# A change to a kernel

A Trainium2 kernel in raw Bass. Each change is traced through the code before it is run; then its result is given, and at the end why.

## The inputs

From the reference program:

~~~python
D_MODEL = 1024
BATCH = 1
SEQ = 512
DEPTH = 2
CHUNK = 64
N_META = 16
HEAD_DIM = 64
N_Q_HEADS = D_MODEL // HEAD_DIM
N_KV_HEADS = N_Q_HEADS // 4
GROUP = N_Q_HEADS // N_KV_HEADS
WINDOW = 128
WINDOW_CHUNKS = WINDOW // CHUNK
CONV_CH = D_MODEL
CONV_K = 31
D_FF = ((8 * D_MODEL // 3 + 127) // 128) * 128
Q_W = N_Q_HEADS * HEAD_DIM
KV_W = N_KV_HEADS * HEAD_DIM
P_IN = 2 * CONV_CH + Q_W + 2 * KV_W + 2 * D_MODEL
EPS = 1e-6
NEG = -1e30
kernel_name = "hybrid_conformer_swa_sink_meta"
_drawn_inputs = setup_inputs
def setup_inputs(seed: int = 0) -> dict:
    key = jax.random.key(seed)
    ks = jax.random.split(key, 24)
    nrm = lambda k, shape, s: jax.random.normal(k, shape, jnp.float32) * s
    gain = lambda k, shape: 1.0 + nrm(k, shape, 0.05)
    return {
        "x": nrm(ks[0], (BATCH, SEQ, D_MODEL), 1.0),
        "meta_tokens": nrm(ks[1], (N_META, D_MODEL), 1.0),
        "ffn1_norm": gain(ks[2], (DEPTH, D_MODEL)),
        "ffn1_w_in": nrm(ks[3], (DEPTH, D_MODEL, 2 * D_FF), D_MODEL ** -0.5),
        "ffn1_w_out": nrm(ks[4], (DEPTH, D_FF, D_MODEL), D_FF ** -0.5),
        "mix_norm": gain(ks[5], (DEPTH, D_MODEL)),
        "w_in": nrm(ks[6], (DEPTH, D_MODEL, P_IN), D_MODEL ** -0.5),
        "gate_bias": nrm(ks[7], (DEPTH, 2 * D_MODEL), 0.02),
        "conv_w": nrm(ks[8], (DEPTH, CONV_K, CONV_CH), CONV_K ** -0.5),
        "conv_b": nrm(ks[9], (DEPTH, CONV_CH), 0.02),
        "conv_ln_g": gain(ks[10], (DEPTH, CONV_CH)),
        "conv_ln_b": nrm(ks[11], (DEPTH, CONV_CH), 0.02),
        "conv_w_out": nrm(ks[12], (DEPTH, CONV_CH, D_MODEL), CONV_CH ** -0.5),
        "q_norm": gain(ks[13], (DEPTH, HEAD_DIM)),
        "k_norm": gain(ks[14], (DEPTH, HEAD_DIM)),
        "attn_sinks": nrm(ks[15], (DEPTH, N_Q_HEADS), 0.5),
        "attn_w_out": nrm(ks[16], (DEPTH, Q_W, D_MODEL), Q_W ** -0.5),
        "w_out": nrm(ks[17], (DEPTH, D_MODEL, D_MODEL), D_MODEL ** -0.5),
        "ffn2_norm": gain(ks[18], (DEPTH, D_MODEL)),
        "ffn2_w_in": nrm(ks[19], (DEPTH, D_MODEL, 2 * D_FF), D_MODEL ** -0.5),
        "ffn2_w_out": nrm(ks[20], (DEPTH, D_FF, D_MODEL), D_FF ** -0.5),
    }
def setup_inputs(seed=0):
    import zlib
    import numpy as np
    out = dict(_drawn_inputs(seed))
    spreads = {}
    factors = {'gate_bias': 8.0,
     'conv_b': 3.191,
     'conv_ln_b': 6.589,
     'q_norm': 8.0,
     'k_norm': 8.0,
     'attn_sinks': 8.0}
    for name, (base, spread) in spreads.items():
        noise = np.random.default_rng([zlib.crc32(name.encode()), seed]).standard_normal(out[name].shape)
        drawn = base * np.exp(spread * noise) if base else spread * noise
        out[name] = __import__('jax').numpy.asarray(drawn.astype(out[name].dtype))
    for name, factor in factors.items():
        out[name] = (out[name] * factor).astype(out[name].dtype)
    return out
~~~

## The kernel

This version passes the check below. Parts that the changes do not touch are left out, as marked.

~~~python
from contextlib import ExitStack
import concourse.bass as bass
from concourse import mybir
F32, F32R = mybir.dt.float32, mybir.dt.float32r
ACT = mybir.ActivationFunctionType
ALU = mybir.AluOpType
AX = mybir.AxisListType
P = 128
DEPTH, D, SEQ, META = 2, 1024, 512, 16
CHUNK, HD, CONV_K = 64, 64, 31
FF = 2816
NT = META + SEQ
# ... lines 13 to 19 stand in the diff
PAD = CHUNK - META
WIN = 2 * CHUNK
NEG = -1e30
EPS = 1e-6
O_B, O_Q = D, 2 * D
O_K = O_Q + NQ * HD
O_V = O_K + NKV * HD
O_GA = O_V + NKV * HD
O_GB = O_GA + D
R_FFN1, R_MIX, R_FFN2, R_CB, R_LG, R_LB, R_GA, R_GB, R_CW = range(9)
ROWS = R_CW + CONV_K
TB_GATE, TB_CONV = R_GA * DEPTH, R_CW * DEPTH
A, B, GA, GB = "a", "b", "ga", "gb"
FILL = [
    [(A, 0), (B, 0), (A, 1), (B, 1), (A, 2), (B, 2), (A, 3), (B, 3)],
    [(GA, 0), (GB, 0), (GA, 1), (GB, 1), (A, 4), (B, 4), (A, 5), (B, 5)],
# ... lines 36 to 54 stand in the diff
T_IN2 = T_MO + KD
T_OUT2 = T_IN2 + 2 * KF
NOUT = T_OUT2 + KD
NPOS = 1 + NCH
SB = 3
# ... lines 60 to 64 left out
def tap_order():
    order, active, left = [], [0], {j: 0 for j in range(KD)}
    nxt = 1
    while active:
# ... lines 69 to 73 left out
        if nxt < KD and (len(order) >= TAPS[5] + TAPS[6] if nxt == 1 else len(active) < 2):
            active.append(nxt)
            nxt += 1
    return order
ORDER = tap_order()
STEP_OF = {tap: n + 1 for n, tap in enumerate(ORDER)}
def tok0(pos):
# ... lines 81 to 88 stand in the diff
        def sb(name, shape, dt=F32, at=ctx):
            return at.enter_context(nc.sbuf_tensor(name, shape, dt))
        def sem(name):
# ... lines 92 to 99 stand in the diff
        prm = sb("prm", [P, KD, DEPTH * ROWS])
        lp = sb("lp", [P, KD, ROWS])
        gnext = sb("gnext", [P, KD])
        qk = sb("qk", [HD, 4])
        gkq = sb("gkq", [HD, DEPTH])
# ... lines 105 to 112 left out
        eps1, eps64, halves = sb("eps1", [P, 1]), sb("eps64", [P, 1]), sb("halves", [P, 2])
        ffn = ExitStack()
        hh, hl = sb("hh", [P, KF, NT], F32R, ffn), sb("hl", [P, KF, NT], F32R, ffn)
# ... lines 116 to 118 left out
        ah, al = sb("ah", [P, KD, NT], F32R, mix), sb("al", [P, KD, NT], F32R, mix)
# ... lines 120 to 122 left out
        kn = sb("kn", [P, PAD + NT], at=mix)
# ... lines 124 to 132 left out
        mh, ml = sb("mh", [P, KD, NT], F32R, mix), sb("ml", [P, KD, NT], F32R, mix)
# ... lines 134 to 140 left out
        pov = ctx.enter_context(nc.psum_tensor("pov", [P, 512], F32))
# ... lines 142 to 153 left out
        def first(post):
# ... lines 155 to 157 left out
        def slot(s, post=False):
            return bank(po[:, 2 * s:2 * s + 2, :], post)
        def cols(ap, post=False):
# ... lines 161 to 163 left out
        def pieces(post):
            return [(0, META, SEQ)] if post else [(h, h * NH, NH) for h in range(2)]
        def two(ap):
# ... lines 167 to 175 stand in the diff
        par_in = sem("par_in")
        const_done, halves_done = sem("const_done"), sem("halves_done")
        gkq_done = sem("gkq_done")
        x_hi, x_sq, x_lo = sem("x_hi"), sem("x_sq"), sem("x_lo")
        acc_done = sem("acc_done")
        stat_ready, std_ready, rms_ready = sem("stat_ready"), sem("std_ready"), sem("rms_ready")
        silu_done, sr_done = sem("silu_done"), sem("sr_done")
        h_hi, h_lo = sem("h_hi"), sem("h_lo")
        lay = sem("lay")
        qsq_ready, ksq_ready = sem("qsq_ready"), sem("ksq_ready")
        qk_stat = sem("qk_stat")
        qstd_ready, kstd_ready, v_ready = sem("qstd_ready"), sem("kstd_ready"), sem("v_ready")
        qrms_ready, krms_ready, kn_ready = sem("qrms_ready"), sem("krms_ready"), sem("kn_ready")
        kn_dup = sem("kn_dup")
        tanh_done, u_ready = sem("tanh_done"), sem("u_ready")
        s_ready, mask_done, m_ready = sem("s_ready"), sem("mask_done"), sem("m_ready")
        max_step, neg_step = sem("max_step"), sem("neg_step")
        exp_done, p_ready = sem("exp_done"), sem("p_ready")
        tr_ready, pt_ready, pv_done = sem("tr_ready"), sem("pt_ready"), sem("pv_done")
        o_hi, o_lo = sem("o_hi"), sem("o_lo")
        conv_step = sem("conv_step")
        den_step, lay0 = sem("den_step"), sem("lay0")
        ln_acc, ln_mu, ln_d, ln_sq, ln_var = (sem(f"ln_{n}") for n in ("acc", "mu", "d", "sq", "var"))
        ln_std, ln_r, ln_y, ln_silu, ln_hi, ln_lo = (
            sem(f"ln_{n}") for n in ("std", "r", "y", "silu", "hi", "lo"))
        mg_sum, mg_hi, mg_lo = (sem(f"mg_{n}") for n in ("sum", "hi", "lo"))
        fin_out = sem("fin_out")
# ... lines 203 to 213 stand in the diff
            return l * 3 + which
        def lead(l):
            return 1 if l == LAST else 0
        def place(l, g, pos):
            if l == LAST:
# ... lines 219 to 222 left out
        def short(l, g, i):
            return l == LAST and (i < 2 or i > 2 and FILL[g][i - 3][0] in (GA, GB))
        @block.sync
# ... lines 226 to 329 stand in the diff
                xm = resid[:, bass.ds(m, 1), t:].rearrange("p k n -> p (k n)")
                func(xh[:, bass.ds(m, 1), t:].rearrange("p k n -> p (k n)"), xm, ACT.Identity,
                     scale=gain).then_inc(x_hi, 1)
                func(sq_of(which)[:, s, t:], xm, ACT.Square).then_inc(x_sq, 1)
            def sq_of(which):
                return sq_m if which == 2 else sq_f[:, :, :]
            def gain_of(row, m):
                if row is None:
                    return gnext[:, bass.ds(m, 1)]
                return lp[:, bass.ds(m, 1), row:row + 1].rearrange("p a b -> p (a b)")
            def std(l, which):
                act.wait_ge(stat_ready, norm(l, which) + 1)
# ... lines 342 to 391 stand in the diff
                if i == (lead(l) if b == 0 else 0):
                    act.wait_ge(m_ready, (l * GROUPS + g) * NBAT + b + 1)
                for h in range(2):
                    scale, bias = qrms[:, b * SB + i, h:h + 1], negm[:, i, h:h + 1]
# ... lines 396 to 400 left out
            def take_pt(l, g, pos):
# ... lines 402 to 408 left out
                func(ptm[:, :], ptr[0:MB, 2 * P:3 * P], ACT.Copy).then_inc(pt_ready, 1)
# ... lines 410 to 412 left out
            def take_o(l, g, b):
                act.wait_ge(pv_done, place(l, g, (b + 1) * SB) + 1)
                dst, src = o_view(ah[:, 2 * g:2 * g + 2, :], l, b)
                func(dst, src, ACT.Copy).then_inc(o_hi, 1)
            def head_std(l, g):
                act.wait_ge(qk_stat, l * GROUPS + g + 1)
                func(qstd[:, lead(l):, :], qss[:, lead(l):, :], ACT.Sqrt, bias=eps64[:, :]).then_inc(qstd_ready, 1)
                func(two(t0[0:HD, :]), pstat[0:HD, :, 0:NH], ACT.Sqrt, bias=eps1[0:HD, :],
                     scale=1.0 / HD).then_inc(kstd_ready, 1)
                func(vw[:, :, :], ptr[:, :].rearrange("p (c d) -> p c d", d=HD), ACT.Copy)
                func(vm[0:META, 0:HD], pov[0:META, 64:64 + HD], ACT.Copy)
                func(vm[:, HD:P], pov[0:MB, 128:128 + HD], ACT.Copy).then_inc(v_ready, 1)
            def fill_tanh(l, g, i):
                kind, j = FILL[g][i - 3]
                if kind == A:
                    return
                act.wait_ge(out_taken, tile(l, T_MIX) + g * GB_N + i + 3)
                if kind == B:
                    func(t1[:, :], t1[:, :], ACT.Tanh, scale=0.5).then_inc(tanh_done, 1)
                else:
                    buf, row = (ga, R_GA) if kind == GA else (gb, R_GB)
                    a = first(l == LAST)
                    func(buf[:, j, a:], buf[:, j, a:], ACT.Tanh, scale=0.5,
                         bias=lp[:, j, row:row + 1])
            def square_q(l, g, j):
                act.wait_ge(out_taken, tile(l, T_MIX) + g * GB_N + j + 3)
# ... lines 439 to 454 stand in the diff
                        take_pt(l, g - 1, 7)
                    if g == 0:
                        std(l, 1)
# ... lines 458 to 466 left out
                    act.wait_ge(out_taken, tile(l, T_MIX) + g * GB_N + 2 + 3)
                    func(t0[0:HD, :], kvp[0:HD, PAD:], ACT.Square).then_inc(ksq_ready, 1)
# ... lines 469 to 500 left out
                    fill_tanh(l, g, 10)
                g = GROUPS - 1
                for pos in (6, 7, 8):
# ... lines 504 to 510 stand in the diff
                a = first(post)
                for k in range(KD):
                    act.wait_ge(ln_d, l * KD + k + 1)
# ... lines 514 to 522 left out
                for k in range(KD):
# ... lines 524 to 527 left out
                    func(xh[:, k, a:], cv[:, k, a:], ACT.Copy).then_inc(ln_hi, 1)
                    if k in (2, 6):
                        block_hi(B_ATT + (7 if k == 2 else 8))
                block_hi(B_ATT + 9)
                for m in range(KD):
# ... lines 533 to 554 stand in the diff
                    if mid and k == (kt - 2 if before else kt // 2):
                        mid()
                    for w, v, end in ((wh, mh_, False), (wh, ml_, False), (wl, mh_, True)):
                        for h, t, width in pieces(post):
                            ins = mm(po[:, 2 * out_slot + h, 0:width], w[:, s, k, :],
                                     v[:, k, t:t + width],
                                     start=begin and k == 0 and w is wh and v is mh_,
                                     stop=last and k == kt - 1 and end, skip_group_check=True)
                if done:
                    ins.then_inc(blk_used, 1)
            def free(l, t):
                pe.wait_ge(out_taken, tile(l, t) + 1)
            def stat(l, which):
                acc = acc_m if which == 2 else acc_f[:, :]
                pe.wait_ge(acc_done, (norm(l, which) + 1) * (KD + 2))
                for h, t, width in pieces(drops(l, which)):
                    ins = mm(pstat[:, h, 0:width], ones[:, :], acc[:, t:t + width], start=True, stop=True)
                ins.then_inc(stat_ready, 1)
            def x_tile(l, which):
# ... lines 574 to 606 stand in the diff
            mm(ptr[:, 0:1], ident[:, :], ones[:, 0:1], start=True, stop=True).then_inc(pv_done, 1)
            def head_stats(l, g):
                pe.wait_ge(ksq_ready, l * GROUPS + g + 1)
                pe.wait_ge(qsq_ready, 2 * (l * GROUPS + g) + 2)
                pe.wait_ge(o_lo, (l * GROUPS + g) * NBAT + 1)
# ... lines 612 to 622 left out
            def scores(l, g, b):
                n = (l * GROUPS + g) * NBAT + b
                if b == 0:
                    pe.wait_ge(kn_dup, 16 * (l * GROUPS + g + 1))
# ... lines 627 to 639 left out
            def turn(l, g, pos):
# ... lines 641 to 653 left out
            def mix_values(l, g, pos):
# ... lines 655 to 662 left out
                dst = pov[:, 0:384].rearrange("p (j n) -> p j n", j=2)[:, :, off:off + w]
# ... lines 664 to 670 left out
            def mixer_in(l):
                for g in range(GROUPS):
                    T = lambda pos, gg=g: turn(l, gg, pos)
                    V = lambda pos, gg=g: mix_values(l, gg, pos)
                    S = lambda b, gg=g: scores(l, gg, b)
                    before = g - 1
                    def do(*steps):
                        return lambda: [f() for f in steps]
                    mids = {7: do(lambda: S(1)), 8: do(lambda: V(0), lambda: T(1)),
# ... lines 680 to 683 left out
                    if g:
                        mids[0] = do(lambda: V(6, before), lambda: T(7, before))
                        ends[0] = do(lambda: V(7, before), lambda: T(8, before))
                        mids[1] = do(lambda: V(8, before))
                    else:
                        mids[0] = do(lambda: stat(l, 1))
# ... lines 690 to 696 stand in the diff
            def attn_out_start(l):
                g = GROUPS - 1
                V = lambda pos: mix_values(l, g, pos)
# ... lines 700 to 713 stand in the diff
                ffn_out(l, 0, B_OUT1, T_OUT1)
                mixer_in(l)
                attn_out_start(l)
                def ln_sum(count, done):
                    pe.wait_ge(ln_acc, l * LN_SUMS + count)
                    for h, t, width in pieces(post):
                        ins = mm(pstat[:, h, 0:width], ones[:, :], acc_m[:, t:t + width],
                                 start=True, stop=True)
                    ins.then_inc(done, 1)
# ... lines 723 to 737 stand in the diff
        @block.vector
        def _(dve):
            tt, ts, stt = nc.vector.tensor_tensor, nc.vector.tensor_scalar, nc.vector.scalar_tensor_tensor
            flat = lambda ap: ap.rearrange("p k n -> p (k n)")
# ... lines 742 to 748 left out
            nc.vector.memset(sdif[:, :, :], 0.0).then_inc(out_taken, 2)
            nc.vector.memset(smax[:, :, :], 0.0).then_inc(o_lo, 1)
            dve.wait_ge(par_in, 48)
            tt(gkq[:, :], qk[:, 0:DEPTH], qk[:, DEPTH:], ALU.mult).then_inc(gkq_done, 1)
# ... lines 753 to 789 left out
            def ffn_in(l, f, n_in, t_in, which):
                rms_of(l, which)
                post = drops(l, which)
                a = first(post)
                def step(t):
                    n = (l * 2 + f) * KF + t
                    dve.wait_ge(rms_ready, norm(l, which) + 1)
                    ready(l, n_in + 2 * t)
                    tt(cols(t0[:, :], post), slot(0, post), cols(rms[:, :], post), ALU.mult).then_inc(out_taken, 1)
                    dve.wait_ge(silu_done, n + 1)
                    tt(t0[:, a:], t0[:, a:], rms[:, a:], ALU.mult).then_inc(sr_done, 1)
                    ready(l, n_in + 2 * t + 1)
                    dve.wait_ge(sr_done, n + 1)
                    tt(cols(t1[:, :], post), slot(1, post), cols(t0[:, :], post), ALU.mult).then_inc(out_taken, 1)
                    dve.wait_ge(h_hi, n + 1)
                    tt(at(hl, t, a), t1[:, a:], at(hh, t, a).bitcast(F32), ALU.subtract).then_inc(h_lo, 1)
                step(0)
                if which == 0:
                    layer_params(l)
                with dve.Fori(1, KF) as t:
                    step(t)
            def resid_out(l, n_out, per, t_out, which, row):
                lw, ww = (l, which) if which < 3 else (l + 1, 0)
                acc = acc_m if ww == 2 else acc_f[:, :]
                post = l == LAST and which > 1
                if lw < DEPTH:
                    nc.vector.memset(acc, 0.0).then_inc(acc_done, 2)
                with dve.Fori(0, KD // 2) as i:
                    for s in range(2):
                        m = 2 * i + s
                        ready(l, n_out + per * m + per - 1)
                        stt(cols(at(resid, m), post), slot(s, post), 0.5, cols(at(resid, m), post), ALU.mult, ALU.add)\
                            .then_inc(out_taken, 1)
                        if lw == DEPTH:
                            continue
                        gain = gnext[:, bass.ds(m, 1)] if row is None else flat(
                            lp[:, bass.ds(m, 1), row:row + 1])
                        x_lo_part(lw, ww, m, s, gain)
            def taps(l, begin, last):
                a = first(l == LAST)
                for j, k in ORDER[begin:last]:
                    u = ub[:, j % U_SLOTS, k + a:k + NT]
                    w = lp[:, j, R_CW + k:R_CW + k + 1]
                    if k == 0:
                        dve.wait_ge(u_ready, l * KD + j + 1)
                        ts(cv[:, j, a:], u, w, lp[:, j, R_CB:R_CB + 1], ALU.mult, ALU.add).then_inc(conv_step, 1)
                    else:
                        dve.wait_ge(conv_step, l * KD * CONV_K + STEP_OF[j, k - 1])
                        stt(cv[:, j, a:], u, w, cv[:, j, a:], ALU.mult, ALU.add).then_inc(conv_step, 1)
            def take(l, g, i):
                n = g * GB_N + i
                ready(l, B_MIX + n)
                if i < 2:
                    dst = qb[:, :, i]
                elif i == 2:
                    dst = kvp[:, PAD:]
                else:
                    kind, j = FILL[g][i - 3]
# ... lines 848 to 853 left out
                    dst = t1[:, :] if kind == B else (ga if kind == GA else gb)[:, j, :]
# ... lines 855 to 876 left out
            def row_max(l, g, b):
# ... lines 878 to 892 left out
                tt(negm[:, :, :], negm[:, :, :], ns, ALU.min).then_inc(neg_step, 1)
                dve.wait_ge(neg_step, n + 1)
                tt(sdif[:, :, :], negm[:, :, :], ns, ALU.subtract).then_inc(m_ready, 1)
            def norm_p(l, g, b):
                n = (l * GROUPS + g) * NBAT + b
                dve.wait_ge(exp_done, n + 1)
                tt(rden[:, :, :], psum[:, :, :], sexp[:, :, :], ALU.add).then_inc(den_step, 1)
# ... lines 900 to 907 left out
            def o_lo_part(l, g, b):
                dve.wait_ge(o_hi, (l * GROUPS + g) * NBAT + b + 1)
                a, z = o_from(l, b), tok0(b * SB + SB - 1) + CHUNK
# ... lines 911 to 924 stand in the diff
                nc.vector.memset(vm[:, :], 0.0)
                rms_of(l, 1)
                dve.wait_ge(rms_ready, norm(l, 1) + 1)
                tap, inputs = 0, 0
                for g in range(GROUPS):
                    for i in range(GB_N):
# ... lines 931 to 943 left out
                            row_max(l, g, 2)
                        if i == 10:
                            o_lo_part(l, g, 1)
# ... lines 947 to 957 stand in the diff
                            row_max(l, g, 1)
                        if i == 9:
                            norm_p(l, g, 2)
                post = l == LAST
                a = first(post)
                def take_att(m):
                    ready(l, B_ATT + m)
                    stt(cols(gb[:, m, :], post), cols(gb[:, m, :], post), 1.0, slot(m % 2, post), ALU.add, ALU.mult)\
                        .then_inc(out_taken, 1)
                late = len(ORDER) - tap
# ... lines 968 to 1001 left out
                for k in range(KD + 1):
                    if k < KD:
                        tt(cv[:, k, a:], cv[:, k, a:], rms[:, a:], ALU.mult).then_inc(ln_y, 1)
# ... lines 1005 to 1012 left out
                for m in range(KD):
# ... lines 1014 to 1016 left out
                    stt(cols(t1[:, :], post), cols(ga[:, m, :], post), 1.0, slot(m % 2, post), ALU.add, ALU.mult)\
                        .then_inc(out_taken, 1)
                    dve.wait_ge(out_taken, tile(l, T_CONV) + m + 3)
                    tt(t1[:, a:], t1[:, a:], gb[:, m, a:], ALU.add).then_inc(mg_sum, 1)
                    dve.wait_ge(mg_hi, l * KD + m + 1)
# ... lines 1022 to 1042 stand in the diff
    import concourse.bacc as bacc
    from concourse.bass_utils import run_bass_kernel_spmd
    nc = bacc.Bacc("TRN2", target_bir_lowering=False, num_devices=1)
    arrays, args = {}, []
    for name, a in laid_out(inputs).items():
        arrays[f"in_{name}"] = a
        args.append(nc.dram_tensor(f"in_{name}", a.shape, mybir.dt.from_np(a.dtype), kind="ExternalInput").ap())
# ... lines 1050 to 1053 left out
~~~

## The check

Each version is built for the chip and then run in the instruction-level simulator with its race detector on. The run must end, and the outputs must be finite and agree with the reference within bounds. A version can fail by a data race, a semaphore race, a deadlock, NaN or inf, wrong values, a read of memory that it has not written, or a refusal by the build. The simulator fills memory that was never written with NaN and refuses most reads of bytes that still belong to an earlier tile. The race detector takes semaphore waits and drains, with what follows from them, as order. Queue order serves between TensorE's matmuls and transposes, except in the row-tile case below; on another engine it does not order a compute instruction's write after an earlier compute instruction's read, whatever the distance. It also counts as data races, when nothing orders them, two engines on one PSUM bank and 32-partition quadrant, reads included; two matmuls from different row tiles of one tiling mode into one bank and quadrant; and two Pool instructions in which different Q7 cores both read or both write the same 16 partitions, the cores being counted from each operand's start partition. A wait on an engine's compute instruction covers its earlier compute instructions. Most reads of SBUF or PSUM bytes last written under another tensor's name are refused, padding included.

## Change 1, to the kernel above

~~~diff
--- before.py
+++ after.py
@@ -13,7 +13,8 @@
 NH = NT // 2
 LAST = DEPTH - 1
 KD, KF = D // P, FF // P
-KB = KF // 2
+OUT_K = ((0, KD), (KD, 2 * KD), (2 * KD, KF))
+SLOTS = 4
 NQ, NKV = D // HD, D // HD // 4
 GROUPS = NKV
 NCH = SEQ // CHUNK
@@ -36,19 +37,18 @@
     [(GA, 2), (GB, 2), (GA, 3), (GB, 3), (A, 6), (B, 6), (A, 7), (B, 7)],
     [(GA, 4), (GB, 4), (GA, 5), (GB, 5), (GA, 6), (GB, 6), (GA, 7), (GB, 7)],
 ]
-CONSTS = 4
+CONSTS = 5
 GB_N = 11
-LO_MIX = GROUPS * GB_N - 2
 TAPS = (9, 8, 7, 6, 7, 8, 3, 7, 4, 5, 8)
 LATE = 9
 U_SLOTS = 4
 LN_SUMS = 2 * KD - 1
-B_IN1, B_OUT1, B_MIX = 0, 2 * KF, 2 * KF + 2 * KD
+B_IN1, B_OUT1, B_MIX = 0, 2 * KF, 2 * KF + 3 * KD
 B_ATT = B_MIX + GROUPS * GB_N
 B_CONV, B_MO = B_ATT + KD, B_ATT + 2 * KD
 B_IN2 = B_MO + KD
 B_OUT2 = B_IN2 + 2 * KF
-NBLK = B_OUT2 + 2 * KD
+NBLK = B_OUT2 + 3 * KD
 T_IN1, T_OUT1, T_MIX = 0, 2 * KF, 2 * KF + KD
 T_ATT = T_MIX + GROUPS * GB_N
 T_CONV, T_MO = T_ATT + KD, T_ATT + 2 * KD
@@ -81,8 +81,33 @@
     return 0 if pos == 0 else META + CHUNK * (pos - 1)
 def npos(pos):
     return META if pos == 0 else CHUNK
-def build(nc, x, params, qk_gain, sinks, ffn1_w_in, ffn1_w_out, w_in, conv_w_out, attn_w_out, w_out,
-          ffn2_w_in, ffn2_w_out, out):
+def block_k(n):
+    for first in (B_OUT1, B_OUT2):
+        if first <= n < first + 3 * KD:
+            a, b = OUT_K[(n - first) % 3]
+            return b - a
+    return KD
+def block_source(n):
+    square = ((B_ATT, "attn_w_out"), (B_CONV, "conv_w_out"), (B_MO, "w_out"))
+    for first, name in ((B_IN1, "ffn1_w_in"), (B_IN2, "ffn2_w_in")):
+        if first <= n < first + 2 * KF:
+            t, up = divmod(n - first, 2)
+            return name, 0, ((t * P + up * FF, P),)
+    for first, name in ((B_OUT1, "ffn1_w_out"), (B_OUT2, "ffn2_w_out")):
+        if first <= n < first + 3 * KD:
+            m, piece = divmod(n - first, 3)
+            return name, OUT_K[piece][0], ((m * P, P),)
+    for first, name in square:
+        if first <= n < first + KD:
+            return name, 0, (((n - first) * P, P),)
+    g, i = divmod(n - B_MIX, GB_N)
+    if i < 2:
+        return "w_in", 0, ((O_Q + (2 * g + i) * P, P),)
+    if i == 2:
+        return "w_in", 0, ((O_K + HD * g, HD), (O_V + HD * g, HD))
+    kind, j = FILL[g][i - 3]
+    return "w_in", 0, (({A: 0, B: O_B, GA: O_GA, GB: O_GB}[kind] + j * P, P),)
+def build(nc, x, params, qk_gain, sinks, weights, weights6, out):
     rows = lambda w: w.rearrange("l (k p) n -> p l k n", p=P)
     ctx = ExitStack()
     with ctx:
@@ -92,8 +117,7 @@
             return ctx.enter_context(nc.semaphore(name))
         resid = sb("resid", [P, KD, NT])
         xh, xl = sb("xh", [P, KD, NT], F32R), sb("xl", [P, KD, NT], F32R)
-        raw = sb("raw", [P, 2, KB, P])
-        wh, wl = sb("wh", [P, 2, KB, P], F32R), sb("wl", [P, 2, KB, P], F32R)
+        wh, wl = sb("wh", [P, SLOTS, KD, P], F32R), sb("wl", [P, SLOTS, KD, P], F32R)
         rms = sb("rms", [P, NT])
         t0, t1 = sb("t0", [P, NT]), sb("t1", [P, NT])
         ident, ones = sb("ident", [P, P]), sb("ones", [P, P])
@@ -167,9 +191,9 @@
             return ap.rearrange("p (h n) -> p h n", h=2)
         def two1(ap):
             return ap.rearrange("p k (h n) -> p (k h) n", h=2)
-        raw_in = [sem("raw_in0"), sem("raw_in1")]
-        hi_done = sem("hi_done")
-        lo_done, lo_mix = sem("lo_done"), sem("lo_mix")
+        w_hi = [sem(f"w_hi{s}") for s in range(SLOTS)]
+        w_neg = sem("w_neg")
+        w_lo = [sem(f"w_lo{s}") for s in range(SLOTS)]
         blk_used = sem("blk_used")
         out_taken = sem("out_taken")
         x_in = [sem(f"x_in{k}") for k in range(KD)]
@@ -203,11 +227,8 @@
         block = ctx.enter_context(nc.Block())
         def blk(l, n):
             return l * NBLK + n
-        def wait_lo(eng, l, n, late):
-            if isinstance(n, int) and B_MIX + 2 <= n < B_ATT:
-                eng.wait_ge(lo_mix, l * LO_MIX + n - B_MIX - 1)
-            else:
-                eng.wait_ge(lo_done, blk(l, n) + 3 - LO_MIX * (l + late))
+        def turn_of(l, n, i=0):
+            return n % SLOTS, (l * NBLK + n) // SLOTS + i + 1
         def tile(l, n):
             return l * NOUT + n
         def norm(l, which):
@@ -226,104 +247,57 @@
         def _(sp):
             def load_x(k):
                 sp.dma_start(resid[:, k, :], x[:, k, :]).then_inc(x_in[k], 16)
-            def load_block(l, n, s, halves, late):
-                wait_lo(sp, l, n - 2, late)
-                for dst, src in halves:
-                    sp.dma_start(dst, src).then_inc(raw_in[s], 16)
-            def square(l, n, s, w, col, layer=None, late=False):
-                src = rows(w)
-                layer = l if layer is None else layer
-                load_block(l, n, s, [
-                    (raw[:, s, k:k + 4, :],
-                     src[:, bass.ds(layer, 1), k:k + 4, bass.ds(col, P)].rearrange("p l k n -> p (l k) n"))
-                    for k in (4, 0)], late)
-            def ffn_pair(l, layer, n_in, w_i, t, late=False):
-                square(l, n_in + 2 * t, 0, w_i, t * P, layer, late)
-                square(l, n_in + 2 * t + 1, 1, w_i, t * P + FF, layer, late)
-            def ffn_loads(l, n_in, n_out, w_i, w_o, start, late=False):
-                with sp.Fori(start, KF) as t:
-                    ffn_pair(l, l, n_in, w_i, t, late)
-                src = rows(w_o)
-                with sp.Fori(0, KD) as m:
-                    for s in range(2):
-                        load_block(l, n_out + 2 * m + s, s, [
-                            (raw[:, s, a:b, :],
-                             src[:, bass.ds(l, 1), s * KB + a:s * KB + b, bass.ds(m * P, P)]
-                             .rearrange("p l k n -> p (l k) n"))
-                            for a, b in ((0, 6), (6, KB))], late)
-            load_x(0)
-            load_x(1)
-            square(0, B_IN1, 0, ffn1_w_in, 0)
-            for k in range(2, KD):
+            for k in range(KD):
                 load_x(k)
-            square(0, B_IN1 + 1, 1, ffn1_w_in, FF)
             for l in range(DEPTH):
-                ffn_loads(l, B_IN1, B_OUT1, ffn1_w_in, ffn1_w_out, 1)
-                src = rows(w_in)
                 for g in range(GROUPS):
-                    for i in range(GB_N):
-                        n = B_MIX + g * GB_N + i
-                        if i == 2:
-                            load_block(l, n, n % 2, [
-                                (raw[:, n % 2, 0:KD, a:a + HD],
-                                 src[:, bass.ds(l, 1), :, c + HD * g:c + HD * g + HD]
-                                 .rearrange("p l k n -> p (l k) n"))
-                                for a, c in ((0, O_K), (HD, O_V))], False)
-                        else:
-                            if i < 2:
-                                col = O_Q + (2 * g + i) * P
-                            else:
-                                kind, j = FILL[g][i - 3]
-                                col = {A: 0, B: O_B, GA: O_GA, GB: O_GB}[kind] + j * P
-                            square(l, n, n % 2, w_in, col)
-                        if i == 7:
-                            sp.wait_ge(kn_ready, l * GROUPS + g + 1)
-                            sp.dma_start(kn[HD:P, PAD:], kn[0:HD, PAD:]).then_inc(kn_dup, 16)
-                for n0, w in ((B_ATT, attn_w_out), (B_CONV, conv_w_out), (B_MO, w_out)):
-                    if n0 == B_ATT:
-                        for s in range(2):
-                            square(l, n0 + s, s, w, s * P)
-                    with sp.Fori(n0 == B_ATT, KD // 2) as i:
-                        for s in range(2):
-                            square(l, n0 + 2 * i + s, s, w, i * 2 * P + s * P, late=True)
-                ffn_loads(l, B_IN2, B_OUT2, ffn2_w_in, ffn2_w_out, 0, True)
-                if l < LAST:
-                    ffn_pair(l + 1, l + 1, B_IN1, ffn1_w_in, 0)
+                    sp.wait_ge(kn_ready, l * GROUPS + g + 1)
+                    sp.dma_start(kn[HD:P, PAD:], kn[0:HD, PAD:]).then_inc(kn_dup, 16)
             for m in range(KD):
                 sp.wait_ge(out_taken, tile(LAST, T_OUT2) + m + 3)
                 sp.dma_start(out[:, m, :], resid[:, m, META:]).then_inc(fin_out, 16)
             sp.wait_ge(fin_out, 16 * KD)
         @block.gpsimd
         def _(pool):
-            nc.gpsimd.memset(eps64[:, :], HD * EPS).then_inc(lo_done, 2)
+            nc.gpsimd.memset(eps64[:, :], HD * EPS).then_inc(const_done, 1)
             nc.gpsimd.memset(ident[:, :], 0.0).then_inc(const_done, 1)
             nc.gpsimd.memset(ones[:, :], 1.0).then_inc(const_done, 1)
             nc.gpsimd.memset(eps1[:, :], EPS).then_inc(const_done, 1)
-            pool.wait_ge(const_done, 3)
+            pool.wait_ge(const_done, 4)
             nc.gpsimd.affine_select(out=ident[:, :], in_=ident[:, :], compare_op=ALU.not_equal, fill=1.0,
                                     base=0, pattern=[[-1, P]], channel_multiplier=1).then_inc(const_done, 1)
-            def lo(l, n, s, k):
-                pool.wait_ge(hi_done, blk(l, n) + 1)
-                nc.gpsimd.tensor_tensor(wl[:, s, 0:k, :], raw[:, s, 0:k, :],
-                                        wh[:, s, 0:k, :].bitcast(F32), ALU.subtract).then_inc(lo_done, 1)
+            source, counts = [], [0, 0]
             for l in range(DEPTH):
-                for n0, count, k in ((B_IN1, 2 * KF, KD), (B_OUT1, 2 * KD, KB),
-                                     (B_MIX, 2, KD), (B_ATT, B_IN2 - B_ATT, KD),
-                                     (B_IN2, 2 * KF, KD), (B_OUT2, 2 * KD, KB)):
-                    with pool.Fori(0, count // 2) as i:
-                        for s in range(2):
-                            lo(l, n0 + 2 * i + s, s, k)
+                for n in range(NBLK):
+                    six = block_k(n) != KD
+                    source.append((weights6 if six else weights)[counts[six], :, :, :])
+                    counts[six] += 1
+            total = DEPTH * NBLK
+            for n in range(total + 1):
+                if n < total:
+                    k = block_k(n % NBLK)
+                    if n >= SLOTS:
+                        pool.wait_ge(blk_used, n - SLOTS + 3)
+                    pool.dma_start(wh[:, n % SLOTS, 0:k, :], source[n]).then_inc(w_hi[n % SLOTS], 16)
+                if n:
+                    m = n - 1
+                    k = block_k(m % NBLK)
+                    pool.wait_ge(w_neg, m + 1)
+                    pool.dma_start(wl[:, m % SLOTS, 0:k, :], source[m], accum_op=ALU.add)\
+                        .then_inc(w_lo[m % SLOTS], 16)
         @block.scalar
         def _(act):
             func = nc.scalar.activation
             act.dma_start(prm[:, :, :], params).then_inc(par_in, 16)
             act.dma_start(qk[:, :], qk_gain).then_inc(par_in, 16)
             act.dma_start(sink[:, :, :, :], sinks).then_inc(par_in, 16)
-            def hi(l, half, s, k):
-                pair = l * (NBLK // 2) + half
-                act.wait_ge(raw_in[s], pair * 32 + 32)
-                act.wait_ge(blk_used, pair * 2 + s + 1)
-                func(wh[:, s, 0:k, :], raw[:, s, 0:k, :], ACT.Copy).then_inc(hi_done, 1)
+            def neg(l, n, i=0):
+                if isinstance(i, int) and l * NBLK + n >= DEPTH * NBLK:
+                    return
+                k = block_k(n % NBLK)
+                s, turn = turn_of(l, n, i)
+                act.wait_ge(w_hi[s], turn * 16)
+                func(wl[:, s, 0:k, :], wh[:, s, 0:k, :].bitcast(F32), ACT.Copy, scale=-1.0).then_inc(w_neg, 1)
             def x_parts(l, which, m, s, gain):
                 act.wait_ge(acc_done, norm(l, which) * (KD + 2) + m + 1)
                 t = first(drops(l, which))
@@ -342,50 +316,49 @@
                 post = drops(l, which)
                 func(cols(t0[:, :], post), bank(pstat, post), ACT.Sqrt, bias=eps1[:, :], scale=1.0 / D)\
                     .then_inc(std_ready, 1)
-            def ffn_in(l, half, f, n_in, t_in, which, nxt):
+            def ffn_in(l, f, n_in, t_in, which):
                 a = first(drops(l, which))
-                def step(t, begins, last):
-                    def hi_s(s):
-                        hi(l, nxt[0] // 2 if last else half + t + 1, s, nxt[1] if last else KD)
-                    if begins:
-                        std(l, which)
-                    hi_s(0)
-                    act.wait_ge(out_taken, tile(l, t_in) + 2 * t + 3)
+                def pair(i):
+                    for j in range(2):
+                        neg(l, n_in + 3 + 2 * j, i)
+                        act.wait_ge(out_taken, tile(l, t_in) + 4 * i + 2 * j + 3)
+                        func(t0[:, a:], t0[:, a:], ACT.Silu).then_inc(silu_done, 1)
+                        neg(l, n_in + 4 + 2 * j, i)
+                        act.wait_ge(out_taken, tile(l, t_in) + 4 * i + 2 * j + 4)
+                        func(hh[:, bass.ds(2 * i + j, 1), a:].rearrange("p k n -> p (k n)"), t1[:, a:], ACT.Copy)\
+                            .then_inc(h_hi, 1)
+                std(l, which)
+                last = KF // 2 - 1
+                with act.Fori(0, last) as i:
+                    pair(i)
+                n_in, i = n_in + 4 * last, 0
+                t_in += 4 * last
+                for j in range(2):
+                    neg(l, n_in + 3 + 2 * j)
+                    act.wait_ge(out_taken, tile(l, t_in) + 2 * j + 3)
                     func(t0[:, a:], t0[:, a:], ACT.Silu).then_inc(silu_done, 1)
-                    hi_s(1)
-                    act.wait_ge(out_taken, tile(l, t_in) + 2 * t + 4)
-                    func(hh[:, bass.ds(t, 1), a:].rearrange("p k n -> p (k n)"), t1[:, a:], ACT.Copy)\
-                        .then_inc(h_hi, 1)
-                step(0, True, False)
-                with act.Fori(1, KF - 1) as t:
-                    step(t, False, False)
-                step(KF - 1, False, True)
-            def resid_out(l, half, t_out, which, row, nxt):
+                    neg(l, n_in + 4 + 2 * j)
+                    act.wait_ge(out_taken, tile(l, t_in) + 2 * j + 4)
+                    func(hh[:, 2 * last + j, a:], t1[:, a:], ACT.Copy).then_inc(h_hi, 1)
+            def x_out(l, m, t_out, which, row):
                 lw, ww = (l, which) if which < 3 else (l + 1, 0)
-                def step(i, last):
-                    for j in range(2):
-                        m = 2 * i + j
-                        for s in range(2):
-                            if last and j:
-                                if nxt:
-                                    hi(l, nxt[0] // 2, s, nxt[1])
-                            else:
-                                hi(l, half + m + 1, s, KB)
-                        x_out(m, j)
-                def x_out(m, j):
-                    if lw == DEPTH:
-                        return
-                    act.wait_ge(out_taken, tile(l, t_out) + m + 3)
-                    x_parts(lw, ww, m, j, gain_of(row, m))
-                return step, x_out
+                if lw == DEPTH:
+                    return
+                act.wait_ge(out_taken, tile(l, t_out) + m + 3)
+                x_parts(lw, ww, m, m % 2, gain_of(row, m))
+            def ffn_out(l, n_out, t_out, which, row):
+                for m in range(KD):
+                    for p in range(3):
+                        neg(l, n_out + 3 * m + p + 3)
+                    x_out(l, m, t_out, which, row)
             act.wait_ge(const_done, CONSTS)
             func(negm[:, 0, 0:1], eps1[:, :], ACT.Copy).then_inc(pt_ready, 1)
             act.wait_ge(par_in, 48)
             for m in range(KD):
                 act.wait_ge(x_in[m], 16)
                 x_parts(0, 0, m, m % 2, prm[:, m, R_FFN1 * DEPTH:R_FFN1 * DEPTH + 1])
-                if m in (1, 5):
-                    hi(0, 0, m // 4, KD)
+                if m in (0, 3, 5):
+                    neg(0, (m + 1) // 2)
             def attn_exp(l, g, b, i):
                 if b == 0 and i < lead(l):
                     return
@@ -439,16 +412,12 @@
                 a = first(l == LAST)
                 func(qsq[:, a:, j], qb[:, a:, j], ACT.Square).then_inc(qsq_ready, 1)
             for l in range(DEPTH):
-                ffn_in(l, B_IN1 // 2, 0, B_IN1, T_IN1, 0, (B_OUT1, KB))
+                ffn_in(l, 0, B_IN1, T_IN1, 0)
                 act.wait_ge(lay, l + 1)
-                step, _ = resid_out(l, B_OUT1 // 2, T_OUT1, 1, R_MIX, (B_MIX, KD))
-                with act.Fori(0, KD // 2 - 1) as i:
-                    step(i, False)
-                step(KD // 2 - 1, True)
+                ffn_out(l, B_OUT1, T_OUT1, 1, R_MIX)
                 for g in range(GROUPS):
                     def h(i):
-                        n = B_MIX + g * GB_N + i + 2
-                        hi(l, n // 2, n % 2, KD)
+                        neg(l, B_MIX + g * GB_N + i + 3)
                     spill = g > 0
                     if spill:
                         take_pt(l, g - 1, 6)
@@ -504,7 +473,7 @@
                     take_pt(l, g, pos)
                 take_o(l, g, 2)
                 def block_hi(n):
-                    hi(l, n // 2, n % 2, KD)
+                    neg(l, n + 1)
                 block_hi(B_ATT + 2)
                 block_hi(B_ATT + 3)
                 post = l == LAST
@@ -533,22 +502,18 @@
                     block_hi(B_CONV + 2 + m)
                     act.wait_ge(mg_sum, l * KD + m + 1)
                     func(mh[:, m, a:], t1[:, a:], ACT.Copy).then_inc(mg_hi, 1)
-                _, x_out = resid_out(l, 0, T_MO, 2, R_FFN2, None)
-                with act.Fori(0, KD // 2) as i:
-                    for s in range(2):
-                        hi(l, (B_MO + 2) // 2 + i, s, KD)
-                        x_out(2 * i + s, s)
-                ffn_in(l, B_IN2 // 2, 1, B_IN2, T_IN2, 2, (B_OUT2, KB))
-                step, _ = resid_out(l, B_OUT2 // 2, T_OUT2, 3, None, (NBLK, KD) if l < LAST else None)
-                with act.Fori(0, KD // 2 - 1) as i:
-                    step(i, False)
-                step(KD // 2 - 1, True)
+                for m in range(KD):
+                    neg(l, B_MO + 3 + m)
+                    x_out(l, m, T_MO, 2, R_FFN2)
+                ffn_in(l, 1, B_IN2, T_IN2, 2)
+                ffn_out(l, B_OUT2, T_OUT2, 3, None)
         @block.tensor
         def _(pe):
             mm, tr = nc.tensor.matmul, nc.tensor.transpose
-            def products(l, n, s, out_slot, kt, mh_, ml_, begin=True, last=True, before=None, mid=None,
-                         k0=0, done=True, post=False, late=False):
-                wait_lo(pe, l, n, late)
+            def products(l, n, out_slot, kt, mh_, ml_, begin=True, last=True, before=None, mid=None,
+                         k0=0, done=True, post=False, i=0):
+                s, turn = turn_of(l, n, i)
+                pe.wait_ge(w_lo[s], turn * 16)
                 for k in range(k0, kt):
                     if before:
                         before(k)
@@ -574,33 +539,29 @@
                 return lambda k: pe.wait_ge(x_lo, norm(l, which) * KD + k + 1)
             def ffn_in(l, n_in, t_in, which):
                 post = drops(l, which)
-                def step(t, begins):
-                    free(l, t_in + 2 * t)
-                    outer = norm(l, which) == 0
-                    products(l, n_in + 2 * t, 0, 0, KD, xh, xl, before=x_tile(l, which) if begins else None,
-                             mid=(lambda: stat(l, which)) if begins and not outer else None, post=post,
-                             late=which == 2)
-                    if begins and outer:
-                        stat(l, which)
-                    free(l, t_in + 2 * t + 1)
-                    products(l, n_in + 2 * t + 1, 1, 1, KD, xh, xl, post=post, late=which == 2)
-                step(0, True)
-                with pe.Fori(1, KF) as t:
-                    step(t, False)
+                def pair(i, begins):
+                    for j in range(2):
+                        first_one = begins and j == 0
+                        outer = norm(l, which) == 0
+                        free(l, t_in + 4 * i + 2 * j)
+                        products(l, n_in + 2 * j, 0, KD, xh, xl, before=x_tile(l, which) if first_one else None,
+                                 mid=(lambda: stat(l, which)) if first_one and not outer else None, post=post, i=i)
+                        if first_one and outer:
+                            stat(l, which)
+                        free(l, t_in + 4 * i + 2 * j + 1)
+                        products(l, n_in + 2 * j + 1, 1, KD, xh, xl, post=post, i=i)
+                pair(0, True)
+                with pe.Fori(1, KF // 2) as i:
+                    pair(i, False)
             def ffn_out(l, f, n_out, t_out):
                 post = drops(l, 2 * f)
-                def step(i, begins):
-                    for j in range(2):
-                        free(l, t_out + 2 * i + j)
-                        for s in range(2):
-                            if begins and j == 0:
-                                pe.wait_ge(h_lo, (l * 2 + f) * KF + KB * (s + 1))
-                            products(l, n_out + 4 * i + 2 * j + s, s, j, KB,
-                                     hh[:, s * KB:(s + 1) * KB, :], hl[:, s * KB:(s + 1) * KB, :],
-                                     begin=s == 0, last=s == 1, post=post, late=f == 1)
-                step(0, True)
-                with pe.Fori(1, KD // 2) as i:
-                    step(i, False)
+                for m in range(KD):
+                    free(l, t_out + m)
+                    for p, (a, b) in enumerate(OUT_K):
+                        if m == 0:
+                            pe.wait_ge(h_lo, (l * 2 + f) * KF + b)
+                        products(l, n_out + 3 * m + p, m % 2, b - a, hh[:, a:b, :], hl[:, a:b, :],
+                                 begin=p == 0, last=p == 2, post=post)
             pe.wait_ge(const_done, CONSTS)
             pe.wait_ge(halves_done, 4)
             tr(ptr[:, 0:P], ident[:, :], ident[:, :]).then_inc(blk_used, 2)
@@ -690,7 +651,7 @@
                     for i in range(GB_N):
                         n = g * GB_N + i
                         free(l, T_MIX + n)
-                        products(l, B_MIX + n, n % 2, n % 2, KD, xh, xl, mid=mids.get(i),
+                        products(l, B_MIX + n, n % 2, KD, xh, xl, mid=mids.get(i),
                                  before=x_tile(l, 1) if n == 0 else None, post=short(l, g, i))
                         if i in ends:
                             ends[i]()
@@ -700,14 +661,14 @@
                 T = lambda pos: turn(l, g, pos)
                 for m in range(2):
                     free(l, T_ATT + m)
-                    products(l, B_ATT + m, m, m, KD - 2, ah, al, last=False, done=False, late=True, post=l == LAST,
+                    products(l, B_ATT + m, m, KD - 2, ah, al, last=False, done=False, post=l == LAST,
                              mid=(lambda: (V(6), T(7))) if m == 0 else (lambda: V(8)))
                     if m == 0:
                         V(7)
                         T(8)
                 pe.wait_ge(o_lo, (l + 1) * GROUPS * NBAT + 1)
                 for m in range(2):
-                    products(l, B_ATT + m, m, m, KD, ah, al, begin=False, k0=KD - 2, late=True, post=l == LAST)
+                    products(l, B_ATT + m, m, KD, ah, al, begin=False, k0=KD - 2, post=l == LAST)
             for l in range(DEPTH):
                 post = l == LAST
                 ffn_in(l, B_IN1, T_IN1, 0)
@@ -723,15 +684,15 @@
                 ln_sum(KD - 1, ln_mu)
                 for m in range(2, KD):
                     free(l, T_ATT + m)
-                    products(l, B_ATT + m, m % 2, m % 2, KD, ah, al, late=True, post=post,
+                    products(l, B_ATT + m, m % 2, KD, ah, al, post=post,
                              mid=(lambda: ln_sum(LN_SUMS, ln_var)) if m == 4 else None)
                 for m in range(KD):
                     free(l, T_CONV + m)
-                    products(l, B_CONV + m, m % 2, m % 2, KD, xh, xl, late=True, post=post,
+                    products(l, B_CONV + m, m % 2, KD, xh, xl, post=post,
                              before=(lambda k: pe.wait_ge(ln_lo, l * KD + k + 1)) if m == 0 else None)
                 for m in range(KD):
                     free(l, T_MO + m)
-                    products(l, B_MO + m, m % 2, m % 2, KD, mh, ml, late=True, post=post,
+                    products(l, B_MO + m, m % 2, KD, mh, ml, post=post,
                              before=(lambda k: pe.wait_ge(mg_lo, l * KD + k + 1)) if m == 0 else None)
                 ffn_in(l, B_IN2, T_IN2, 2)
                 ffn_out(l, 1, B_OUT2, T_OUT2)
@@ -911,14 +872,9 @@
                 src = pov[:, 0:384].rearrange("p (j n) -> p j n", j=2)[:, :, 0:z - a]
                 js = slice(2 * g, 2 * g + 2)
                 tt(al[:, js, a:z], src, ah[:, js, a:z].bitcast(F32), ALU.subtract).then_inc(o_lo, 1)
-            def lo(l, n):
-                s = n % 2
-                dve.wait_ge(hi_done, blk(l, n) + 1)
-                tt(flat(wl[:, s, 0:KD, :]), flat(raw[:, s, 0:KD, :]), flat(wh[:, s, 0:KD, :]).bitcast(F32),
-                   ALU.subtract).then_inc(lo_mix, 1)
             for l in range(DEPTH):
                 ffn_in(l, 0, B_IN1, T_IN1, 0)
-                resid_out(l, B_OUT1, 2, T_OUT1, 1, R_MIX)
+                resid_out(l, B_OUT1, 3, T_OUT1, 1, R_MIX)
                 nc.vector.memset(ub[:, :, 0:CONV_K - 1], 0.0)
                 nc.vector.memset(kvp[:, 0:PAD], 0.0)
                 nc.vector.memset(kn[:, 0:PAD], 0.0)
@@ -947,11 +903,7 @@
                         n = tap
                         while n < min(tap + TAPS[i], len(ORDER)) and ORDER[n][0] < inputs:
                             n += 1
-                        before = min(tap + 3, n)
-                        taps(l, tap, before)
-                        if g * GB_N + i + 2 < GROUPS * GB_N:
-                            lo(l, B_MIX + g * GB_N + i + 2)
-                        taps(l, before, n)
+                        taps(l, tap, n)
                         tap = n
                         inputs += glu(l, g, i)
                         if i == 6:
@@ -1022,21 +974,28 @@
                     tt(ml[:, m, a:], t1[:, a:], mh[:, m, a:].bitcast(F32), ALU.subtract).then_inc(mg_lo, 1)
                 resid_out(l, B_MO, 1, T_MO, 2, R_FFN2)
                 ffn_in(l, 1, B_IN2, T_IN2, 2)
-                resid_out(l, B_OUT2, 2, T_OUT2, 3, None)
-_INS = ["ffn1_w_in", "ffn1_w_out", "w_in", "conv_w_out", "attn_w_out", "w_out", "ffn2_w_in", "ffn2_w_out"]
+                resid_out(l, B_OUT2, 3, T_OUT2, 3, None)
 def laid_out(inputs):
     import numpy as np
     f = {name: np.asarray(a) for name, a in inputs.items()}
     tiles = lambda a: np.ascontiguousarray(a.T.reshape(KD, P, a.shape[0]).transpose(1, 0, 2))
     rows = [f[n] for n in ("ffn1_norm", "mix_norm", "ffn2_norm", "conv_b", "conv_ln_g", "conv_ln_b")]
     rows += [f["gate_bias"].reshape(2 * DEPTH, D), f["conv_w"].reshape(DEPTH * CONV_K, D)]
+    whole, short = [], []
+    for l in range(DEPTH):
+        for n in range(NBLK):
+            name, k0, columns = block_source(n)
+            k = block_k(n)
+            w = np.concatenate([f[name][l, k0 * P:(k0 + k) * P, c:c + n_] for c, n_ in columns], axis=1)
+            (whole if k == KD else short).append(w.reshape(k, P, P).transpose(1, 0, 2))
     heads = f["attn_sinks"].reshape(DEPTH, GROUPS, 2, 2).transpose(2, 0, 1, 3)
     return {
         "x": tiles(np.concatenate([f["meta_tokens"], f["x"][0]])),
         "params": tiles(np.concatenate(rows)),
         "qk_gain": np.ascontiguousarray(np.concatenate([f["q_norm"], f["k_norm"]]).T),
         "sinks": np.ascontiguousarray(np.tile(heads, (HD, 1, 1, 1))),
-        **{name: np.ascontiguousarray(f[name]) for name in _INS},
+        "weights": np.stack(whole),
+        "weights6": np.stack(short),
     }
 def kernel(**inputs):
     import numpy as np
~~~

### Trace

1. The diff, hunk by hunk.
   - Constants: `KB` gives way to `OUT_K` and `SLOTS = 4`. `CONSTS` becomes 5, and out-projection blocks go from 2 to 3 per tile.
   - `block_k` and `block_source` are added, and `build` takes `weights` and `weights6`.
   - `raw` is removed. `wh` and `wl` become `[P, 4, KD, P]`.
   - Semaphores `raw_in`, `hi_done`, `lo_done` and `lo_mix` give way to `w_hi[4]`, `w_neg` and `w_lo[4]`. `turn_of` replaces `wait_lo`.
   - SP: weight loads go; x loads, the `kn` duplicate and output stores stay.
   - Pool: constants, then one DMA loop that writes `wh` and accumulates into `wl`.
   - ACT: `neg` writes `wl = -wh`; the FFN, residual and mixer schedules are renumbered.
   - PE: `products` waits on `w_lo[s]`; the slot comes from `turn_of`.
   - DVE: `lo` is removed, and `resid_out` uses 3 blocks per tile.
   - Host: weight blocks are packed.

2. Block numbers. KF = 22 and KD = 8, so B_OUT1 = 44, B_MIX = 68, B_ATT = 112, B_CONV = 120, B_MO = 128, B_IN2 = 136, B_OUT2 = 180 and NBLK = 204. Since 204 % 4 = 0, slot `n % SLOTS` agrees with Pool's global `n % SLOTS` in both layers. B_IN2 % 4 = 0 too. A pair consumes 4 blocks, so `i` adds exactly one turn: block 7 has slot 3 and turn 2, whether reached as n = 3 with i = 1 or directly.

3. Space and constants. Before, `raw`, `wh` and `wl` took 3 × 2 × 11 × 512 = 33792 bytes per partition. Now two buffers take 2 × 4 × 8 × 512 = 32768, which is smaller. The constants make four memset increments and one from `affine_select`, 5 in all. Pool's wait for 4 covers the memsets before the select, so the new numbering holds.

4. Can Pool overwrite a slot still in use? It waits `blk_used, n - SLOTS + 3`. The initial transpose gives 2, and block b raises the count to b + 3. For n = 4 the wait is 3, which is block 0 consumed. For n = 203 it is 202, which is block 199. PE consumed that block after its `w_lo`, which followed `w_neg`, so the ACT read of `wh` precedes it as well. This also leaves only one `w_hi` DMA in flight per semaphore, so a wait for `turn * 16` is a full count. The slot reuse closes on the `blk_used` wait.

5. Are the DMA operands legal? Both come from GpSimd. The Trainium skill's DMA page allows accumulate and cast only on SWDGE; a float32 source into a float32r destination is a cast, and `accum_op=ALU.add` is an accumulate. How the two combine in one descriptor the Trainium skill does not say. The accumulate reads its destination, as the same page warns, so `wl` must hold bytes beforehand. The only other writer of `wl` is ACT's `neg`.

6. Which blocks does ACT negate, and in which order? Pool's m-th accumulate waits only on the count `w_neg >= m + 1`, so the k-th `neg` on ACT must be that of block k.
   - Inside `ffn_in`, `pair(0)` negates n_in+3, +4, +5 and +6. `act.Fori(0, last)` with last = 10 runs i = 0..9 and reaches 42; the tail adds 43, 44, 45 and 46. Thus `ffn_in` covers 3..46.
   - `ffn_out` takes n_out + 3m + p + 3, from 47 to 70 = B_MIX + 2.
   - `h(i)` takes B_MIX + i + 3, from B_MIX + 3 on. At g = 3, i = 10 this reaches B_ATT + 2, if `h` is called once per i (those lines are left out).
   - `block_hi(B_ATT + 2)` gives B_ATT + 3, continuing the sequence; the B_MO loop runs B_MO+3 to B_MO+10 = B_IN2 + 2.
   - The next FFN starts at B_IN2 + 3. B_OUT2 ends at 206, or layer 1's blocks 0, 1 and 2; the last layer returns early there.
   Therefore the prologue of layer 0 must supply exactly blocks 0, 1 and 2.

7. The prologue reads `if m in (0, 3, 5): neg(0, (m + 1) // 2)`. By hand: m = 0 gives 1 // 2 = 0; m = 3 gives 4 // 2 = 2; m = 5 gives 6 // 2 = 3. The blocks negated are 0, 2 and 3. Block 1 is absent, and block 3 is negated again in `pair(0)` at i = 0, j = 0. Does some other line write slot 1 of `wl` first? The next slot-1 entry is block 5, from `neg(l, n_in + 3 + 2 * j, i)` with j = 1, in the same pair. It waits `w_hi[1] >= 32`, that is, the load of block 5, which Pool issues only after `blk_used >= 4`, when PE has finished block 1. So no `neg` writes `wl[:, 1]` before block 1 is used.

8. Does a wait stop Pool instead? Running it:
   - n = 0: load block 0.
   - n = 1: load block 1, wait `w_neg >= 1` (block 0's `neg`), accumulate into slot 0.
   - n = 2: load block 2, wait `w_neg >= 2`. ACT's second `neg` is block 2's, which waits `w_hi[2] >= 16`; that load has just been issued, so it ends and the count is 2. Pool then accumulates `source[1]` into `wl[:, 1, 0:8, :]`.
   - n = 3: load block 3; ACT's third `neg` takes slot 3, the count is 3, and the accumulate for block 2 goes ahead.
   - n = 4: wait `blk_used >= 3`; block 0 gets consumed after `w_lo[0] >= 16`.
   No deadlock arises here, because the count matches although the block does not. The accumulate reads SBUF bytes of `wl` that no instruction has written.

9. Does the repeated `neg` of block 3 add a race? Block 3's accumulate needs `w_neg >= 4`, which is the second `neg` of that block, so it follows both writes. `wh` slot 3 is not reloaded until block 3 is used. The two writes are ordered by `std`'s `stat_ready` wait between them, which follows `x_sq` of m = 7; in value, the repetition only rewrites equal values.

10. Consequence of step 8. The simulator fills unwritten memory with NaN, so if the read were let through, `wl[:, 1]` would become NaN plus the weight. PE waits `w_lo[1] >= 16` for block 1 and multiplies `wl` by `xh` into output slot 1, the up half of the first FFN tile. DVE's second product in `step(0)` then takes it. If the unwritten read were not caught as such, it would appear as NaN soon afterwards.

11. Remaining places. SP's output wait, `out_taken` on T_OUT2 + m + 3, is unchanged. PE's `h_lo` waits of 8, 16 and 22 match `OUT_K`. DVE's `per = 3` waits for the last piece. None precedes block 1 in time.

12. Weighing. The missing negation of block 1 is certain on every schedule, and its accumulate is nearly the first weight operation. The forecast is a read of never-written `wl` slot 1, with a NaN report as the close alternative for the same cause.

Verdict before the run: it reads memory that it has not written, or goes out of bounds (chance of passing: 3 in 100).

### Result

The version read memory that it had not written, or went out of bounds.

~~~text
RuntimeError: Attempt to read data for sbuf tensor wl (id: 10) accessed memory that's uninitialized
~~~

## Trying a fix

Steps 7 and 8 found this fault. The message's `wl` read is the accumulate of `source[1]` into slot 1: `w_neg` reached 2 through block 2. The prologue must negate blocks 0, 1 and 2, in that order.

~~~diff
--- before.py
+++ after.py
@@ -358,5 +358,5 @@
                 act.wait_ge(x_in[m], 16)
                 x_parts(0, 0, m, m % 2, prm[:, m, R_FFN1 * DEPTH:R_FFN1 * DEPTH + 1])
-                if m in (0, 3, 5):
+                if m in (0, 1, 3):
                     neg(0, (m + 1) // 2)
             def attn_exp(l, g, b, i):
~~~

With m = 0, 1 and 3, `(m + 1) // 2` gives blocks 0, 1 and 2, so every accumulate finds its own negated slot and `ffn_in` continues at block 3. Each load is issued before Pool waits on the preceding block's negation, so no cycle arises. Space and counts stay the same. The remaining risk is what the first fault hid: the float32r accumulate's values, and the order of `neg` calls in left-out mixer lines. The repair probably passes. Chance of passing: 83 in 100.

The patched version passed the check.

The run confirms the cause and the patch: with blocks 0, 1 and 2 negated in order, the build and the simulator's check pass, though the patched version was not run on a chip. The pass also clears the two risks that the forecast left open, the float32r accumulate's values and the `neg` calls in left-out mixer lines. The patch cures the fault, adds no wait and gives up no part of the change.

## Why change 1 failed

The rule comes from the Trainium skill's DMA page (an accumulating DMA reads its destination and writes it later) and from the check, which refuses unwritten reads. Before the change, `wl` was only written by its producers: `lo` stored `raw` minus `wh` there and read nothing of it, so no earlier content mattered.

A chip would be harmed (not run): slot 1 would hold leftover bytes plus the whole weight instead of the weight minus `wh`, and block 1's product would be wrong.

The trace in hindsight. The forecast was right, and step 7 decided it by running the prologue by hand. Step 8 rightly saw that the second increment of `w_neg` came from block 2, so that Pool did not stop and the accumulate for block 1 went ahead.

One slip, in step 10: "DVE's second product in `step(0)`". The multiply that reads `slot(1, post)` is the third; `t0 * rms` stands between.

Step 6 rested on left-out lines for the calls of `h` and said so. The patched version settles, in the simulator, step 5's doubt about `accum_op` into a float32r destination and, with every later `neg` unchanged, step 6's sequence. Step 9's repeated `neg` of block 3 is gone there, because the prologue ends at block 2.

To carry over. When a shared counter gates per-slot work, as `w_neg` gates the accumulates here, list the block each increment stands for from the prologue on. A count that is met does not show that the right slot was written before an accumulating DMA reads it.
